# A change to a kernel

A Trainium2 kernel in Tile. Each change is traced through the code before it is run; then its result is given, and at the end why.

## The inputs

From the reference program:

~~~python
D_MODEL = 1024
BATCH = 1
SEQ = 256
DEPTH = 2
CHUNK = 64
Q_BLOCK = 128
N_A_LAYERS = DEPTH // 2
N_B_LAYERS = DEPTH - N_A_LAYERS
DIFF_HEADS = 8
DIFF_HEAD_DIM = D_MODEL // (2 * DIFF_HEADS)
DIFF_V_DIM = 2 * DIFF_HEAD_DIM
SB_HEADS = 16
SB_HEAD_DIM = D_MODEL // SB_HEADS
PEER_HEADS = 8
PEER_N_KEYS = 128
PEER_N_EXPERTS = PEER_N_KEYS * PEER_N_KEYS
PEER_TOPK = 16
PEER_QUERY_DIM = 128
PEER_HALF = PEER_QUERY_DIM // 2
PEER_TOKEN_BLOCK = 128
ROPE_THETA = 10000.0
LN_EPS = 1e-5
RMS_EPS = 1e-5
DEEPNORM_ALPHA = (2.0 * DEPTH) ** 0.25
DEEPNORM_BETA = (8.0 * DEPTH) ** -0.25
DEPTH_2 = 1
N_HEADS = 8
HEAD_DIM = D_MODEL // N_HEADS
ATTN_WIDTH = N_HEADS * HEAD_DIM
ROT_DIM = HEAD_DIM // 4
ROPE_THETA_2 = 500000.0
MOBA_BLOCK = 256
MOBA_TOPK = 3
Q_CHUNK = 32
LRU_WIDTH = D_MODEL
LRU_BLOCKS = 4
LRU_BLOCK_WIDTH = LRU_WIDTH // LRU_BLOCKS
CONV_WIDTH = 4
LRU_C = 8.0
D_FF = 4 * D_MODEL
NORM_EPS = 1e-6
MASK_VALUE = -1e30
_drawn_inputs = setup_inputs
def setup_inputs(seed=0):
    out = dict(first_inputs(seed))
    for name, value in second_inputs(seed + 1).items():
        if name != "x":
            out[name + "_2"] = value
    return out
def setup_inputs(seed=0):
    import zlib
    import numpy as np
    out = dict(_drawn_inputs(seed))
    spreads = {}
    factors = {'subln_g_a': 3.643, 'conv_b_2': 2.686, 'b_rg_a_2': 49.081, 'b_rg_i_2': 23.731}
    for name, (base, spread) in spreads.items():
        noise = np.random.default_rng([zlib.crc32(name.encode()), seed]).standard_normal(out[name].shape)
        drawn = base * np.exp(spread * noise) if base else spread * noise
        out[name] = jnp.asarray(drawn.astype(out[name].dtype))
    for name, factor in factors.items():
        out[name] = (out[name] * factor).astype(out[name].dtype)
    return out
~~~

## The kernel

This version passes the check below. Parts that the changes do not touch are left out, as marked.

~~~python
import math
from contextlib import ExitStack
import numpy as np
import concourse.bass as bass
import concourse.tile as tile
from concourse import mybir
F32 = mybir.dt.float32
F32R = mybir.dt.float32r
F16 = mybir.dt.float16
U16 = mybir.dt.uint16
I32 = mybir.dt.int32
AF = mybir.ActivationFunctionType
ALU = mybir.AluOpType
AX = mybir.AxisListType
P = 128
D = 1024
T = 256
NB = 2
KD = D // P
ALPHA = (2.0 * 2) ** 0.25
NEG = -1e30
LOWEST = -3.4028234663852886e38
GSCALE = 2.0 ** 14
NJ = 4
PARTS = 3
DEFER = 6
ROUTE_US = 1.25
GROUP_US = 1.65
GSPLIT = 112
class Stream:
    def __init__(self, nc, raw, parts, srcs, ahead, split_ahead):
        self.nc, self.raw, self.parts, self.srcs = nc, raw, parts, srcs
        self.ahead, self.split_ahead = ahead, split_ahead
        self.loaded, self.cut, self.used = [], [], 0
        self.own, self.extra = {}, 0
    def load(self, upto):
        while len(self.loaded) < min(upto, len(self.srcs)):
            i = len(self.loaded)
            t = self.raw.tile([P, 1024], F32, tag="raw", name=f"raw{i}")
            self.nc.sync.dma_start(t, self.srcs[i])
            self.loaded.append(t)
    def split(self, upto, oldest):
        while len(self.cut) < min(upto, len(self.srcs)):
# ... lines 44 to 52 left out
            hi = pool.tile([P, 1024], F32R, tag="hi" + n, name=f"hi{i}")
            lo = pool.tile([P, 1024], F32R, tag="lo" + n, name=f"lo{i}")
            self.nc.scalar.copy(hi, raw)
            self.nc.vector.tensor_sub(lo, raw, hi)
            self.loaded[i] = None
            self.cut.append((hi, lo))
    def next(self):
        i = self.used
        self.used += 1
        self.load(i + 1 + self.ahead)
        self.split(i + 1 + self.split_ahead + self.extra, i)
        got = self.cut[i]
        self.cut[i] = None
        return got
    def keep(self, first, count, pool):
        for i in range(self.used + first, self.used + first + count):
            assert i >= len(self.cut)
            self.own[i] = pool
class Background:
    def __init__(self):
        self.live, self.owed, self.taken, self.budget = [], {}, 0, 0.0
    def add(self, gen):
        self.live.append(gen)
    def two_banks(self):
        while self.taken == 2:
            yield
        self.taken += 1
# ... lines 80 to 95 left out
    def drain(self):
        while self.live:
            self.tick()
class Kernel:
    def __init__(self, tc, ctx, a):
# ... lines 101 to 103 left out
        self.const = ctx.enter_context(tc.tile_pool(name="const", bufs=1))
        self.psp = ctx.enter_context(tc.tile_pool(name="psp", bufs=1, space=bass.MemoryType.PSUM))
        self.dram = ctx.enter_context(tc.tile_pool(name="dram", bufs=1, space=bass.MemoryType.DRAM))
        raw = ctx.enter_context(tc.tile_pool(name="raw", bufs=4))
        parts = ctx.enter_context(tc.tile_pool(name="parts", bufs=PARTS))
# ... lines 109 to 111 left out
        self.xh = c.tile([P, KD, T], F32R, tag="xh", name="xh")
        self.xl = c.tile([P, KD, T], F32R, tag="xl", name="xl")
        self.passed = []
        self.jd = c.tile([P, NB, D], F32, tag="jd", name="jd")
        self.eps = {}
        for eps in (1e-5, 1e-6):
            self.eps[eps] = c.tile([P, 1], F32, tag=f"eps{eps}", name=f"eps{eps}")
            self.nc.gpsimd.memset(self.eps[eps], eps)
        self.ident = c.tile([P, P], F32, tag="ident", name="ident")
        self.nc.sync.dma_start(self.ident, a["c_ident"])
    def ps(self, tag):
        self.n += 1
        return self.psp.tile([P, 512], F32, tag=tag, name=f"ps_{tag}{self.n}", bufs={"acc": 4, "h": 2, "m": 2}[tag])
    def mm3(self, out, lh, ll, rh, rl, start, stop):
        mm = self.nc.tensor.matmul
        mm(out, lh, rh, start=start, stop=False)
        mm(out, lh, rl, start=False, stop=False)
        mm(out, ll, rh, start=False, stop=stop)
    def part(self, hi, lo, src):
        self.nc.scalar.copy(hi, src)
        self.nc.vector.tensor_sub(lo, src, hi)
    def proj_t(self, xh, xl, banks="h"):
        hi, lo = self.st.next()
        hi = hi.rearrange("p (k n) -> p k n", k=KD)
        lo = lo.rearrange("p (k n) -> p k n", k=KD)
        o = self.ps(banks)[:, :T]
        for k in range(KD):
            rh, rl = (x[k // 2][:, k % 2] if isinstance(x, tuple) else x[:, k] for x in (xh, xl))
            self.mm3(o, hi[:, k], lo[:, k], rh, rl, k == 0, k == KD - 1)
        return o
    def mm_n(self, acc, xh, xl, hi, lo, start, stop):
        mm = self.nc.tensor.matmul
        for x, w, a, b in ((xh, hi, start, False), (xh, lo, False, False), (xl, hi, False, stop)):
            for half in range(2):
                mm(acc[half], x, w[:, half * 512 : half * 512 + 512], start=a, stop=b)
    def proj_n(self, xh, xl, count, pool, defer, ready=None):
        self.st.keep(count - defer, defer, pool)
        acc, held = None, []
# ... lines 150 to 153 left out
                acc = [[self.ps("acc") for _ in range(2)] for _ in range(NB)]
# ... lines 155 to 168 left out
    def proj_half(self, xh, xl, dst, banks="h"):
        acc = [self.ps(banks) for _ in range(NB)]
        mm = self.nc.tensor.matmul
        for j in range(4):
            hi, lo = self.st.next()
# ... lines 174 to 181 left out
        for b in range(NB):
            self.nc.scalar.copy(dst[:, b], acc[b])
        self.bg.tick()
    def junction(self, first):
        ctx = ExitStack()
        jp = ctx.enter_context(self.tc.tile_pool(name=f"j{self.n}", bufs=1, side="right", reuse_waits="tile"))
        self.n += 1
        self.st.keep(first, NJ, jp)
        return ctx
    def half_pass(self, b, tiles):
        acc = self.ps("h")
# ... lines 193 to 202 left out
        if b:
            for i, ps in enumerate(self.passed):
                self.nc.scalar.copy(self.jd[:, i, :512], ps)
            self.passed = []
    def rsqrt(self, pool, out, v, eps, scale=1.0):
        nc = self.nc
        x, y, z = (pool.tile([P, 1], F32, tag=f"rs_{c}", name=f"rs{c}{self.n}", bufs=2) for c in "xyz")
        self.n += 1
        nc.scalar.activation(y, v, AF.Ln, scale=scale, bias=self.eps[eps])
        nc.scalar.activation(y, y, AF.Exp, scale=-0.5)
        nc.vector.tensor_scalar(x, v, scale, eps, ALU.mult, ALU.add)
        yield
        nc.vector.scalar_tensor_tensor(z, y, y, x, ALU.mult, ALU.mult)
        nc.vector.tensor_scalar(z, z, -0.5, 1.5, ALU.mult, ALU.add)
        nc.vector.tensor_tensor(out, y, z, ALU.mult)
        yield
    def bcast(self, pool, src, tag):
        t = pool.tile([P, D], F32, tag=tag, name=f"{tag}{self.n}")
        self.n += 1
        self.nc.sync.dma_start(t, src.unsqueeze(0).to_broadcast([P, D]))
        return t
    def gains(self, pool, tag, *srcs, late=None):
        t = pool.tile([P, len(srcs), D], F32, tag=tag, name=f"gains{self.n}")
        self.n += 1
        for i, src in enumerate(srcs):
            load = lambda i=i, src=src: self.nc.sync.dma_start(t[:, i], src.unsqueeze(0).to_broadcast([P, D]))
            if late is None:
                load()
            else:
                late.append(load)
        return [t[:, i] for i in range(len(srcs))]
    def transposed(self, b, h, src, dst=None):
        ps = self.ps("m")
        for j in range(4):
            k = h * 4 + j
            self.nc.tensor.transpose(ps[:, j * P : j * P + P], src[:, k * P : k * P + P], self.ident)
        v = ps.rearrange("p (k t) -> p k t", k=4)
        sl = (slice(None), slice(h * 4, h * 4 + 4), slice(b * P, b * P + P))
        xh, xl = dst or (self.xh, self.xl)
        self.part(xh[sl], xl[sl], v)
    def norm(self, pool, b, acc, x, g, beta):
        nc = self.nc
        y = pool.tile([P, D], F32, tag="ln_y", name=f"lny{self.n}", bufs=2)
        st = pool.tile([P, 2, 6], F32, tag="ln_s", name=f"lns{self.n}", bufs=2)
        mv = pool.tile([P, 2], F32, tag="ln_m", name=f"lnm{self.n}", bufs=2)
        r = pool.tile([P, 1], F32, tag="ln_r", name=f"lnr{self.n}", bufs=2)
# ... lines 249 to 264 left out
    def layer_norm(self, pool, acc, x, g, beta, after=None):
        tiles = []
# ... lines 267 to 297 left out
            out += [a["w_rg2"][half], a["w_rg2"][2 + half]]
        out += [w[8 + j] for j in range(8)] + [a["w_ba2"][j] for j in range(8)] + [a["w_bl2"][j] for j in range(8)]
        out += [a["w_out2"][j] for j in range(8)] + [a["w_up2"][j] for j in range(32)] + [a["w_down2"][j] for j in range(32)]
        return out
    def plan_peer(self, layer):
        a = self.a
        return [x[layer, i] for x, n in ((a["peer_w_q"], 8), (a["peer_u"], P), (a["peer_v"], P)) for i in range(n)]
    def layer0(self, pool_x):
        nc, tc, a = self.nc, self.tc, self.a
        with ExitStack() as ctx:
            one = ctx.enter_context(tc.tile_pool(name="l0", bufs=1))
            tctx = ctx.enter_context(ExitStack())
            two = tctx.enter_context(tc.tile_pool(name="l0b", bufs=2))
            nc.scalar.preload_act_table_set("natural_log_exp_and_others")
            xt = one.tile([P, KD, T], F32, tag="xt", name="xt0")
            for i in range(4):
                nc.scalar.dma_start(xt[:, 2 * i : 2 * i + 2], a["xT"][:, 2 * i : 2 * i + 2])
                if i < 2:
                    self.st.load(i + 1)
            for i in range(4):
                sl = (slice(None), slice(2 * i, 2 * i + 2))
                self.part(self.xh[sl], self.xl[sl], xt[sl])
                if i < 2:
                    self.st.split(i + 1, 0)
            cos = one.tile([P, T], F32, tag="cos", name="cos0")
            sin = one.tile([P, T], F32, tag="sin", name="sin0")
            nc.sync.dma_start(cos, a["c_cos"])
            nc.sync.dma_start(sin, a["c_sin"])
            ones = one.tile([P, P], F32, tag="ones", name="ones0")
            nc.gpsimd.memset(ones, 1.0 / P)
            lp = one.tile([P, 4, 64], F32, tag="lp", name="lp0")
            nc.sync.dma_start(lp.rearrange("p a b -> p (a b)"), a["lam"].unsqueeze(0).to_broadcast([P, 256]))
            gcol = one.tile([P, 1], F32, tag="gcol", name="gcol0")
            nc.sync.dma_start(gcol, a["subln"])
            nc.vector.tensor_scalar(gcol, gcol, 0.8, None, ALU.mult)
            lprod = one.tile([P, 2, 64], F32, tag="lprod", name="lprod0")
            ls = one.tile([P, 2], F32, tag="ls", name="ls0")
            lam = one.tile([P, 1], F32, tag="lamc", name="lam0")
            nc.vector.tensor_tensor(lprod, lp[:, 0:4:2], lp[:, 1:4:2], ALU.mult)
            nc.vector.tensor_reduce(ls, lprod, AX.X, ALU.add)
            nc.scalar.activation(ls, ls, AF.Exp)
            nc.vector.tensor_tensor(lam, ls[:, 0:1], ls[:, 1:2], ALU.subtract)
            nc.vector.tensor_scalar(lam, lam, 0.8 - 0.6 * math.exp(0.0), None, ALU.add)
            x = pool_x.tile([P, NB, D], F32, tag="x", name="x0")
            oh = one.tile([P, KD, T], F32R, tag="oh", name="oh0")
            ol = one.tile([P, KD, T], F32R, tag="ol", name="ol0")
            v = self.jd
            halves, past, done = set(), set(), set()
            def rope(o, n):
                z = two.tile([P, T], F32, tag="z", name=f"z{n}")
                sw = two.tile([P, T], F32, tag="sw", name=f"sw{n}", bufs=4)
                mc = two.tile([P, T], F32, tag="mc", name=f"mc{n}", bufs=4)
                r = two.tile([P, T], F32, tag="rr", name=f"rr{n}", bufs=4)
                nc.scalar.copy(z, o)
                nc.vector.tensor_tensor(mc, o, cos, ALU.mult)
                for q in range(4):
                    to, src = slice(32 * q, 32 * q + 32), slice(32 * (q ^ 1), 32 * (q ^ 1) + 32)
                    nc.gpsimd.tensor_tensor(sw[to], z[src], sin[src], ALU.mult)
                yield
                nc.vector.tensor_tensor(r, mc, sw, ALU.add)
                yield r
            def scores(q, k):
                s = [self.ps("acc") for _ in range(2)]
                for qb in range(NB):
                    for m in range(2):
                        rows = slice(64 * m, 64 * m + 64)
                        nc.tensor.matmul(
                            s[m][:, P * qb : P * qb + P * (qb + 1)],
                            q[rows, qb * P : qb * P + P],
                            k[rows, : P * (qb + 1)],
                            start=True,
                            stop=True,
                            tile_position=(64 * m, 0),
                        )
                return s
            def head(h, s):
                blocks = (slice(0, P), slice(P, 3 * P))
                p = two.tile([P, 2, 3 * P], F32, tag="p", name=f"p{h}", bufs=3)
                aa = two.tile([P, 3, P], F32, tag="aa", name=f"aa{h}", bufs=3)
                mx = two.tile([P, 2, 2], F32, tag="mx", name=f"mx{h}", bufs=4)
                sm = two.tile([P, 2, 2], F32, tag="sm", name=f"sm{h}", bufs=4)
                for m in range(2):
                    late = s[m][:64, 64:448].rearrange("p (a b) -> p a b", b=64)[:, 0:5:4]
                    nc.vector.memset(late, NEG)
                    for qb in range(NB):
                        nc.vector.tensor_reduce(mx[:, qb, m : m + 1], s[m][:, blocks[qb]], AX.X, ALU.max)
                nc.vector.tensor_scalar(mx, mx, -0.125, None, ALU.mult)
                yield
                for m in range(2):
                    for qb in range(NB):
                        nc.scalar.activation(
                            p[:, m, blocks[qb]],
                            s[m][:, blocks[qb]],
                            AF.Exp,
                            bias=mx[:, qb, m : m + 1],
                            scale=0.125,
                            accum_out=sm[:, qb, m : m + 1],
                        )
                past.add(h)
                yield
                nc.vector.reciprocal(sm, sm)
                nc.vector.tensor_scalar(sm[:, :, 1], sm[:, :, 1], lam, None, ALU.mult)
                af = aa.rearrange("p a b -> p (a b)")
                for qb in range(NB):
                    c = blocks[qb]
                    nc.vector.tensor_scalar(p[:, 1, c], p[:, 1, c], sm[:, qb, 1:2], None, ALU.mult)
                    nc.vector.scalar_tensor_tensor(af[:, c], p[:, 0, c], sm[:, qb, 0:1], p[:, 1, c], ALU.mult, ALU.subtract)
                yield
                yield from self.bg.two_banks()
                at = self.ps("m")
                for i in range(3):
                    nc.tensor.transpose(at[:, i * P : i * P + P], aa[:, i], self.ident)
                yield
                ast = two.tile([P, 3 * P], F32, tag="ast", name=f"ast{h}", bufs=6)
                nc.scalar.copy(ast, at[:, : 3 * P])
                yield
                while h // 4 not in halves:
                    yield
                yield from self.bg.two_banks()
                o = self.ps("m")[:, :T]
                dv = slice(h * P, h * P + P)
                nc.tensor.matmul(o, v[:, 0, dv], ast[:, :T], start=True, stop=False)
                nc.tensor.matmul(o[:, P:T], v[:, 1, dv], ast[:, T:], start=False, stop=True)
                sq = two.tile([P, T], F32, tag="sq", name=f"sq{h}", bufs=4)
                of = two.tile([P, T], F32, tag="of", name=f"of{h}", bufs=4)
                nc.scalar.activation(sq, o, AF.Square)
                nc.scalar.copy(of, o)
                yield
                yield from self.bg.two_banks()
                ms = self.ps("m")[:, :T]
                nc.tensor.matmul(ms, ones, sq, start=True, stop=True)
                yield
                rs = two.tile([P, T], F32, tag="rs", name=f"rs{h}")
                nc.scalar.activation(rs, ms, AF.Ln, bias=self.eps[1e-5])
                nc.scalar.activation(rs, rs, AF.Exp, scale=-0.5)
                nc.vector.scalar_tensor_tensor(of, of, gcol, rs, ALU.mult, ALU.mult)
                yield
                self.part(oh[:, h], ol[:, h], of)
                done.add(h)
            def chunk(h, parts):
                q, k = (next(r) for r in parts)
                yield
                yield
                self.bg.add(head(h, scores(q, k)))
            def qk_head(h):
                parts = []
                for i in "qk":
                    parts.append(rope(self.proj_t(self.xh, self.xl), f"{i}0{h}"))
                    next(parts[-1])
                    self.bg.tick()
                self.bg.add(chunk(h, parts))
            self.proj_half(self.xh, self.xl, v[:, :, :512])
            halves.add(0)
            nc.sync.dma_start(x, a["x"].rearrange("(b p) d -> p b d", p=P))
            for h in range(KD):
                qk_head(h)
            self.proj_half(self.xh, self.xl, v[:, :, 512:])
            halves.add(1)
            gb, bb = self.gains(one, "xt", a["ln_g"][0, 0], a["ln_b"][0, 0])
            j = self.junction(KD)
            acc = self.proj_n(oh, ol, KD, one, 3, lambda k: k in done and len(past) == 8)
            tctx.close()
            two = tctx.enter_context(tc.tile_pool(name="l0n", bufs=1, reuse_waits="tile"))
            self.layer_norm(two, acc, x, gb, bb)
            j.close()
            return x
    def layer1(self, spill):
        nc, tc, a = self.nc, self.tc, self.a
        mm = nc.tensor.matmul
        with ExitStack() as ctx:
            one = ctx.enter_context(tc.tile_pool(name="l1", bufs=1))
            tctx = ctx.enter_context(ExitStack())
            two = tctx.enter_context(tc.tile_pool(name="l1b", bufs=2))
            nc.scalar.preload_act_table_set("natural_log_exp_and_others")
            W = 3 * P
            mask = one.tile([P, W], F32, tag="mask", name="mask1")
            nc.sync.dma_start(mask, a["c_mask1"])
            tri = one.tile([P, 2, P], F32, tag="tri", name="tri1")
            nc.sync.dma_start(tri, a["c_tri"])
            oh = one.tile([P, KD, T], F32R, tag="oh", name="oh1")
            ol = one.tile([P, KD, T], F32R, tag="ol", name="ol1")
            x = one.tile([P, NB, D], F32, tag="x", name="x1")
            halves, past, done = set(), set(), set()
            def head(c, hh, z):
                n = f"1{c}{hh}"
                f32 = lambda t: two.tile([P, W], F32, tag=t, name=t + n)
                zm = two.tile([P, W], F32, tag="zm", name="zm" + n, bufs=4)
                nc.vector.tensor_tensor(zm, z[:, :W], mask, ALU.add)
                yield
                e = f32("e")
                nc.scalar.activation(e, zm, AF.Abs)
                nc.scalar.activation(e, e, AF.Exp, scale=-1.0)
                nc.scalar.activation(e, e, AF.Ln, bias=1.0)
                yield
                sp = f32("sp")
                nc.vector.scalar_tensor_tensor(sp, zm, 0.0, e, ALU.max, ALU.add)
                yield
                r = self.ps("acc")
                mm(r[:, :W], tri[:, 0], sp, start=True, stop=False)
                mm(r[:, P : 2 * P], tri[:, 1], sp[:, 2 * P :], start=False, stop=True)
                yield
                w = two.tile([P, W], F32, tag="w", name="w" + n, bufs=10)
                nc.vector.tensor_tensor(w, zm, r[:, :W], ALU.subtract)
                yield
                nc.scalar.activation(w, w, AF.Exp)
                past.add((c, hh))
                yield
                while c // 4 not in halves:
                    yield
                yield from self.bg.two_banks()
                o = self.ps("m")[:, :T]
                v, dv = self.jd, slice(c * P, c * P + P)
                mm(o, v[:, 0, dv], w[:, :T], start=True, stop=False)
                mm(o[:, P:T], v[:, 1, dv], w[:, T:], start=False, stop=True)
                yield
                rows = slice(64 * hh, 64 * hh + 64)
                self.part(oh[rows, c], ol[rows, c], o[rows])
                done.add((c, hh))
            def chunk(c, k, q):
                zs = [self.ps("acc") for _ in range(2)]
                for hh in range(2):
                    r = slice(64 * hh, 64 * hh + 64)
                    mm(zs[hh][:, :T], k[r, :P], q[r], start=True, stop=True, tile_position=(64 * hh, 0))
                for hh in range(2):
                    r = slice(64 * hh, 64 * hh + 64)
                    mm(zs[hh][:, T:W], k[r, P:], q[r, P:], start=True, stop=True, tile_position=(64 * hh, 0))
                for hh in range(2):
                    self.bg.add(head(c, hh, zs[hh]))
                yield
            halves.add(0)
            nc.sync.dma_start(x, spill)
            for c in range(KD):
                k, q = (two.tile([P, T], F32, tag=t, name=f"{t}1{c}") for t in "kq")
                nc.scalar.copy(k, self.proj_t(self.xh, self.xl))
                self.bg.tick()
                nc.scalar.activation(q, self.proj_t(self.xh, self.xl), AF.Copy, scale=0.125)
                self.bg.tick()
                self.bg.add(chunk(c, k, q))
            self.proj_half(self.xh, self.xl, self.jd[:, :, 512:])
            halves.add(1)
            gb = self.bcast(one, a["ln_g"][1, 0], "lng")
            bb = self.bcast(one, a["ln_b"][1, 0], "lnb")
            j = self.junction(KD)
            acc = self.proj_n(oh, ol, KD, one, 4, lambda c: {(c, 0), (c, 1)} <= done and len(past) == 16)
            tctx.close()
            two = tctx.enter_context(tc.tile_pool(name="l1n", bufs=1, reuse_waits="tile"))
            self.layer_norm(two, acc, x, gb, bb)
            j.close()
            nc.sync.dma_start(spill, x)
    def peer(self, layer, spill, begin):
        nc, tc, a = self.nc, self.tc, self.a
        mm = nc.tensor.matmul
        H = self.dram.tile([P, P, T], F32, tag="H", name=f"H{layer}", bufs=1)
        gctx, lctx, rctx = ExitStack(), ExitStack(), ExitStack()
        G = []
        hl, ring = [], self.jd.rearrange("p a d -> p (a d)")
        def fetch(upto):
            while len(hl) < min(upto, P // 2):
                n = len(hl)
                c = n % 3 * 512
                hl.append(ring[:, c : c + 512].rearrange("p (a t) -> p a t", a=2))
                nc.scalar.dma_start(hl[n], H[:, 2 * n : 2 * n + 2])
        with ExitStack() as ctx:
            one = ctx.enter_context(tc.tile_pool(name=f"u1{layer}", bufs=1))
            two = ctx.enter_context(tc.tile_pool(name=f"u2{layer}", bufs=2))
            rp = rctx.enter_context(tc.tile_pool(name=f"r{layer}", bufs=1, side="right"))
            iota = one.tile([P, P], F16, tag="iota", name=f"iota{layer}")
            iotak = rp.tile([P, 16, 8], F16, tag="iotak", name=f"iotak{layer}")
            sk = rp.tile([P, 8, P], F32, tag="sk", name=f"sk{layer}")
            nc.sync.dma_start(sk.rearrange("p h n -> p (h n)"), a["sub_keys"][layer])
            nc.sync.dma_start(iota, a["c_iota"])
            nc.sync.dma_start(iotak, a["c_iotak"])
            IX = [rp.tile([P, 2, 16, 8], U16, tag=f"ix{b}", name=f"ix{layer}{b}") for b in range(NB)]
            PO = [rp.tile([P, 16, 8], U16, tag=f"po{b}", name=f"po{layer}{b}") for b in range(NB)]
            GS = [rp.tile([P, 16, 8], F32, tag=f"gs{b}", name=f"gs{layer}{b}") for b in range(NB)]
            twice = lambda v: v.rearrange("p (t r) -> p t r", r=2)
            *IDT, GH, GL = (twice(ring[:, 1024 + 256 * i : 1280 + 256 * i].bitcast(F16)) for i in range(4))
            halves = {0}
            def top16(vals, idx, src, w):
                nc.vector.max(vals[:, :8], src)
                nc.vector.max_index(idx[0], vals[:, :8], src)
                nc.vector.match_replace(w, vals[:, :8], src, LOWEST)
                nc.vector.max(vals[:, 8:], w)
                nc.vector.max_index(idx[1], vals[:, 8:], w)
            scores = {}
            def score():
                for h in range(8):
                    while h // 4 not in halves or len(scores) > 1:
                        yield
                    ps = self.ps("m")
                    for b in range(NB):
                        nc.tensor.transpose(ps[:, b * P : b * P + P], self.jd[:, b, h * P : h * P + P], self.ident)
                    yield
                    qt = rp.tile([P, T], F32, tag="qt", name=f"qt{layer}{h}", bufs=2)
                    nc.scalar.copy(qt, ps[:, :T])
                    yield
                    sc = [self.ps("acc") for _ in range(2)]
                    for b in range(NB):
                        t = slice(b * P, b * P + P)
                        for c in range(2):
                            r = slice(64 * c, 64 * c + 64)
                            mm(sc[c][:, t], qt[r, t], sk[r, h], start=True, stop=True, tile_position=(64 * c, 0))
                    yield
                    scores[h] = sc
            def routing():
                for h in range(8):
                    while h not in scores:
                        yield
                    sc = scores[h]
                    for b in range(NB):
                        vt = rp.tile([P, 2, 16], F32, tag="vt", name=f"vt{layer}{h}{b}")
                        scr = rp.tile([P, 512], F32, tag="scr", name=f"scr{layer}{h}{b}")
                        w, cf = scr[:, :256], scr[:, 256:]
                        for c in range(2):
                            top16(vt[:, c], (IX[b][:, c, :8, h], IX[b][:, c, 8:, h]), sc[c][:, b * P : b * P + P], w[:, c * P : c * P + P])
                            yield 1.0
                        nc.vector.tensor_tensor(
                            cf.rearrange("p (a b) -> p a b", a=16),
                            vt[:, 0].unsqueeze(2).to_broadcast([P, 16, 16]),
                            vt[:, 1].unsqueeze(1).to_broadcast([P, 16, 16]),
                            ALU.add,
                        )
                        gs = rp.tile([P, 16], F32, tag="gs16", name=f"gs16{layer}{h}{b}")
                        nc.vector.max(gs[:, :8], cf)
                        nc.vector.max_index(PO[b][:, :8, h], gs[:, :8], cf)
                        nc.vector.match_replace(w, gs[:, :8], cf, LOWEST)
                        yield 1.34
                        nc.vector.max(gs[:, 8:], w)
                        nc.vector.max_index(PO[b][:, 8:, h], gs[:, 8:], w)
                        nc.vector.tensor_copy(GS[b][:, :, h], gs)
                        if b:
                            del scores[h]
                        yield 0.75
                for b in range(NB):
                    gm = rp.tile([P, 1, 8], F32, tag="gm", name=f"gm{layer}{b}")
                    nc.vector.tensor_copy(gm, GS[b][:, 0:1])
                    nc.vector.tensor_tensor(GS[b], GS[b], gm.to_broadcast([P, 16, 8]), ALU.subtract)
                yield
                for b in range(NB):
                    nc.scalar.activation(GS[b], GS[b], AF.Exp)
                yield
                for b in range(NB):
                    sm = rp.tile([P, 8], F32, tag="gsum", name=f"gsum{layer}{b}")
                    nc.vector.tensor_reduce(sm, GS[b].rearrange("p j h -> p h j"), AX.X, ALU.add)
                    nc.vector.reciprocal(sm, sm)
                    nc.vector.tensor_tensor(GS[b], GS[b], sm.unsqueeze(1).to_broadcast([P, 16, 8]), ALU.mult)
                    ids = []
                    for c in range(2):
                        pu = rp.tile([P, 16, 8], U16, tag="pu", name=f"pu{layer}{b}{c}")
                        pf = rp.tile([P, 16, 8], F16, tag="pf", name=f"pf{layer}{b}{c}")
                        xf = rp.tile([P, 16, 8], F16, tag="xf", name=f"xf{layer}{b}{c}")
                        if c == 0:
                            nc.vector.tensor_scalar(pu, PO[b], 4, None, ALU.logical_shift_right)
                        else:
                            nc.vector.tensor_scalar(pu, PO[b], 15, None, ALU.bitwise_and)
                        nc.vector.tensor_copy(pf, pu)
                        nc.vector.tensor_copy(xf, IX[b][:, c])
                        idf = rp.tile([P, 16, 8], F32, tag=f"idf{c}", name=f"idf{layer}{b}{c}")
                        yield 0.5
                        for k in (0, 8):
                            e = rp.tile([P, 8, 16, 8], F16, tag="scr", name=f"e{layer}{b}{c}{k}")
                            full = [P, 8, 16, 8]
                            nc.vector.tensor_tensor(
                                e,
                                iotak[:, k : k + 8].unsqueeze(2).to_broadcast(full),
                                pf.unsqueeze(1).to_broadcast(full),
                                ALU.is_equal,
                            )
                            nc.vector.tensor_tensor(e, e, xf[:, k : k + 8].unsqueeze(2).to_broadcast(full), ALU.mult)
                            yield 1.2
                            for n in (4, 2, 1):
                                nc.vector.tensor_tensor(e[:, :n], e[:, :n], e[:, n : 2 * n], ALU.add)
                            if k == 0:
                                nc.vector.tensor_copy(idf, e[:, 0])
                            else:
                                nc.vector.tensor_tensor(idf, idf, e[:, 0], ALU.add)
                            yield 0.8
# ... lines 675 to 684 left out
                    gsc = rp.tile([P, P], F32, tag="gsc", name=f"gsc{layer}{b}")
# ... lines 686 to 691 left out
                for c, first, end in ((gctx, GSPLIT, P), (lctx, 0, GSPLIT)):
                    gp = c.enter_context(tc.tile_pool(name=f"g{layer}{first}", bufs=1, side="right"))
                    G.append((gp.tile([P, end - first, T], F32, tag="G", name=f"G{layer}{first}"), first, end))
                oh = {}
                for q in range(T // 4 + 2):
                    if q < T // 4:
                        t = slice(4 * q, 4 * q + 4)
                        full = [P, 4, P // 2, 2]
                        oh1 = one.tile(full, F16, tag="oh1", name=f"oh1{layer}{q}")
                        oh[q] = two.tile([P, 3, 4, P], F16, tag="oh3", name=f"oh3{layer}{q}", bufs=3)
# ... lines 702 to 708 left out
                    if q >= 2:
                        g, o = q - 2, oh.pop(q - 2)
                        ps = self.ps("acc")
                        for j in range(4):
                            out = ps[:, j * P : j * P + P]
                            mm(out, o[:, 0, j], o[:, 1, j], start=True, stop=False)
                            mm(out, o[:, 0, j], o[:, 2, j], start=False, stop=True)
                        for gt, first, end in G:
                            nc.scalar.activation(
# ... lines 718 to 726 left out
            hp = ctx.enter_context(tc.tile_pool(name=f"u3{layer}", bufs=2))
            def store(i):
                if i in hs:
                    nc.sync.dma_start(H[:, 2 * i : 2 * i + 2], hs.pop(i))
# ... lines 731 to 733 left out
            for i in range(P):
                o = self.proj_t(self.xh, self.xl)
                if i % 2 == 0:
                    hs[i // 2] = hp.tile([P, 2, T], F32, tag="hs", name=f"hs{layer}{i}")
# ... lines 738 to 746 left out
        with ExitStack() as ctx:
            vx = ctx.enter_context(tc.tile_pool(name=f"vx{layer}", bufs=1, reuse_waits="tile"))
            vctx = ctx.enter_context(ExitStack())
            two = vctx.enter_context(tc.tile_pool(name=f"v2{layer}", bufs=3, reuse_waits="tile"))
# ... lines 751 to 753 left out
            def weigh():
                i = len(wl)
                fetch(i // 2 + 3)
                w = ring[:, 1536 + i % 2 * T : 1536 + (i % 2 + 1) * T]
                pool, n = (two, "") if i < last else (lp, str(i))
                wh, wo = (pool.tile([P, T], F32R, tag=t + n, name=f"{t}{layer}{i}") for t in ("wh", "wo"))
                g, first, _ = G[0 if i >= GSPLIT else 1]
                nc.vector.tensor_tensor(w, g[:, i - first], hl[i // 2][:, i % 2], ALU.mult)
                wl.append((wh, wo))
                return wh, wo, w
            for i in range(2):
                self.part(*weigh())
            nc.scalar.preload_act_table_set("natural_log_exp_and_others")
            acc = [[self.ps("acc") for _ in range(2)] for _ in range(NB)]
            held = []
            for i in range(P):
                if i == GSPLIT:
                    lctx.close()
                    j = self.junction(P - i)
                    lp = lctx.enter_context(tc.tile_pool(name=f"ln{layer}", bufs=1, side="right", reuse_waits="tile"))
# ... lines 774 to 777 left out
                if i == P // 2:
                    xr = vx.tile([P, NB, D], F32, tag="xr", name=f"xr{layer}")
# ... lines 780 to 784 left out
                if more:
                    self.part(*more)
                wh, wo = wl[i]
                for b in range(NB):
# ... lines 789 to 797 left out
            tp = ctx.enter_context(tc.tile_pool(name=f"n{layer}", bufs=1, reuse_waits="tile"))
# ... lines 799 to 803 left out
    def mean_square(self, pool, out, halves, eps):
        nc = self.nc
        junk = pool.tile([P, 512], F32, tag="ms_j", name=f"msj{self.n}", bufs=2)
        ss = pool.tile([P, 2], F32, tag="ms_s", name=f"mss{self.n}", bufs=2)
        for h in range(2):
            nc.scalar.activation(junk, halves[h], AF.Square, accum_out=ss[:, h : h + 1])
        yield
        nc.vector.tensor_tensor(ss[:, 0:1], ss[:, 0:1], ss[:, 1:2], ALU.add)
        yield from self.rsqrt(pool, out, ss[:, 0:1], eps, 1.0 / D)
    def pre_norm(self, pool, x, gain):
        nc = self.nc
        r = pool.tile([P, 1], F32, tag="pn_r", name=f"pnr{self.n}", bufs=2)
        u = pool.tile([P, D], F32, tag="ln_y", name=f"pnu{self.n}", bufs=2)
# ... lines 817 to 826 left out
    def post_norm(self, pool, acc, x, gain, out=None):
        nc = self.nc
        r = pool.tile([P, 1], F32, tag="qn_r", name=f"qnr{self.n}", bufs=2)
        u = pool.tile([P, D], F32, tag="qn_u", name=f"qnu{self.n}", bufs=2)
# ... lines 831 to 841 left out
    def softplus_neg(self, pool, out, lam):
        nc = self.nc
        e, y, y2, acc = (pool.tile([P, KD], F32, tag=f"sp_{c}", name=f"sp_{c}") for c in ("e", "y", "y2", "a"))
# ... lines 845 to 859 left out
    def block2(self, spill):
        nc, tc, a = self.nc, self.tc, self.a
        mm = nc.tensor.matmul
        outer = ExitStack()
        keep = outer.enter_context(tc.tile_pool(name="b2o", bufs=1))
        with ExitStack() as ctx:
            one = ctx.enter_context(tc.tile_pool(name="b2", bufs=1))
            two = ctx.enter_context(tc.tile_pool(name="b2b", bufs=2))
            W = 3 * P
            kn = one.tile([P, NB, D], F32, tag="kn", name="kn2")
            rr, aa = ([one.tile([P, 2, T], F32, tag=f"{t}{i}", name=f"{t}{i}2") for i in range(4)] for t in ("rr", "aa"))
            gl, ii, xc, gg, ga = (one.tile([P, KD, T], F32, tag=t, name=t + "2") for t in ("gl", "ii", "xc", "gg", "ga"))
            cos = one.tile([P, NB, 16], F32, tag="cos", name="cos2")
            sin = one.tile([P, NB, 16], F32, tag="sin", name="sin2")
            nc.sync.dma_start(cos, a["c_cos2"])
            nc.sync.dma_start(sin, a["c_sin2"])
            cv = one.tile([P, KD, 8], F32, tag="cv", name="cv2")
            nc.sync.dma_start(cv, a["cols2"])
            mask = one.tile([P, W], F32, tag="mask", name="mask2")
            nc.sync.dma_start(mask, a["c_mask2"])
            qk = [self.jd, kn]
            v = keep.tile([P, NB, D], F32, tag="vh", name="v2")
            ah = one.tile([P, KD, T], F32R, tag="ah", name="ah2")
            al = one.tile([P, KD, T], F32R, tag="al", name="al2")
            blocks = (slice(0, P), slice(P, W))
            finished, gated, gelus, lru_out = set(), set(), set(), []
            def rope(t, half):
                for b in range(NB):
                    z = t[:, b, half * 512 : half * 512 + 512].rearrange("p (h d) -> p h d", h=4)
                    x1, x2 = z[:, :, :16], z[:, :, 16:32]
                    c, s = (y[:, b : b + 1].to_broadcast([P, 4, 16]) for y in (cos, sin))
                    m = [one.tile([P, 4, 16], F32, tag=f"rm{j}", name=f"rm{j}{self.n}{b}") for j in range(4)]
                    for o, (i, j) in zip(m, ((x1, c), (x2, s), (x2, c), (x1, s))):
                        nc.vector.tensor_tensor(o, i, j, ALU.mult)
                    nc.vector.tensor_tensor(x1, m[0], m[1], ALU.subtract)
                    nc.vector.tensor_tensor(x2, m[2], m[3], ALU.add)
                self.n += 1
            def head(h):
                n = f"2{h}"
                d = slice(h * P, h * P + P)
                pt = self.ps("acc")
                for i in range(2):
                    for b in range(NB):
                        c = (2 * i + b) * P
                        nc.tensor.transpose(pt[:, c : c + P], qk[i][:, b, d], self.ident)
                yield
                th = two.tile([P, 2, T], F32, tag="th", name="th" + n)
                nc.scalar.copy(th.rearrange("p a b -> p (a b)"), pt)
                yield
                s = self.ps("acc")
                for qb in range(NB):
                    q, k = slice(qb * P, qb * P + P), slice(0, (qb + 1) * P)
                    mm(s[:, blocks[qb]], th[:, 0, q], th[:, 1, k], start=True, stop=True)
                yield
                sm = two.tile([P, W], F32, tag="sm", name="sm" + n)
                p = two.tile([P, W], F32, tag="p", name="p" + n)
                mx = two.tile([P, 2], F32, tag="mx", name="mx" + n)
                su = two.tile([P, 2], F32, tag="su", name="su" + n)
                nc.vector.tensor_tensor(sm, s[:, :W], mask, ALU.add)
                scale = P ** -0.5
                for qb in range(NB):
                    nc.vector.tensor_reduce(mx[:, qb : qb + 1], sm[:, blocks[qb]], AX.X, ALU.max)
                nc.vector.tensor_scalar(mx, mx, -scale, None, ALU.mult)
                yield
                for qb in range(NB):
                    nc.scalar.activation(
                        p[:, blocks[qb]], sm[:, blocks[qb]], AF.Exp, bias=mx[:, qb : qb + 1], scale=scale, accum_out=su[:, qb : qb + 1]
                    )
                yield
                nc.vector.reciprocal(su, su)
                for qb in range(NB):
                    nc.vector.tensor_scalar(p[:, blocks[qb]], p[:, blocks[qb]], su[:, qb : qb + 1], None, ALU.mult)
                yield
                yield
                yield from self.bg.two_banks()
                at = self.ps("m")
                for i in range(3):
                    c = slice(i * P, i * P + P)
                    nc.tensor.transpose(at[:, c], p[:, c], self.ident)
                yield
                pt = two.tile([P, W], F32, tag="pt", name="pt" + n)
                nc.scalar.copy(pt, at[:, :W])
                yield
                yield from self.bg.two_banks()
                o = self.ps("m")[:, :T]
                mm(o, v[:, 0, d], pt[:, :T], start=True, stop=False)
                mm(o[:, P:T], v[:, 1, d], pt[:, T:], start=False, stop=True)
                yield
                self.part(ah[:, h], al[:, h], o)
                finished.add(h)
            def lru():
                decay = one.tile([P, KD], F32, tag="decay", name="decay2")
                lam = one.tile([P, KD], F32, tag="lam", name="lam2")
# ... lines 953 to 958 left out
                for i in range(4 + 3):
# ... lines 960 to 972 left out
                    if 0 <= i - 2 < 4:
                        sq[i - 2] = two.tile([P, 2, T], F32, tag="m2", name=f"m2{i - 2}")
# ... lines 975 to 985 left out
                for i in range(4 + 2):
# ... lines 987 to 993 left out
                    if i >= 2:
                        lh, ll = (one.tile([P, 2, T], F32R, tag=f"{t}{i - 2}", name=f"l{t}{i}") for t in ("rr", "aa"))
                        self.part(lh, ll, xc[:, pairs[i - 2]])
                        lru_out.append((lh, ll))
                    if 0 <= i - 1 < 4:
# ... lines 999 to 1001 left out
            def heads():
                for h in range(8):
                    self.bg.add(head(h))
                    yield
                    yield
            def project(dst, c):
                nc.scalar.copy(dst[:, c], self.proj_t(self.xh, self.xl))
            for dst in (qk[0], qk[1], v):
                for half in range(2):
# ... lines 1011 to 1016 left out
            for half in range(2):
                ch = one.tile([P, 4, T], F32R, tag="ch", name=f"ch{half}")
                cl = one.tile([P, 4, T], F32R, tag="cl", name=f"cl{half}")
                for j in range(4):
                    c = half * 4 + j
                    o = self.proj_t(self.xh, self.xl)
                    xp = two.tile([P, T + 3], F32, tag="xp", name=f"xp{c}")
                    nc.gpsimd.memset(xp[:, :3], 0.0)
                    nc.scalar.copy(xp[:, 3:], o)
                    y = xc[:, c]
                    nc.scalar.activation(y, o, AF.Identity, scale=cv[:, c, 3:4], bias=cv[:, c, 4:5])
# ... lines 1028 to 1030 left out
                    for dst in (ga, gl):
                        project(dst, c)
                        if dst is ga:
                            self.part(ch[:, j], cl[:, j], y)
                        self.bg.tick()
                nc.scalar.preload_act_table(AF.Sigmoid)
# ... lines 1037 to 1066 left out
            xp = outer.enter_context(tc.tile_pool(name="b2x", bufs=1, side="right"))
            x = xp.tile([P, NB, D], F32, tag="x", name="x2")
            nc.sync.dma_start(x, spill)
            gains = self.gains(xp, "gains", a["attn_post_norm_2"][0], a["mlp_pre_norm_2"][0])
            mh = keep.tile([P, KD, T], F32R, tag="vh", name="mh2")
            ml = keep.tile([P, KD, T], F32R, tag="vl", name="ml2")
            for c in range(KD + 1):
                if c < KD:
                    o = self.proj_t(*zip(*lru_out), "acc")
                if c:
                    self.part(mh[:, c - 1], ml[:, c - 1], gl[:, c - 1])
                if c < KD:
                    nc.vector.tensor_tensor(gl[:, c], o, gl[:, c], ALU.mult)
                    nc.vector.tensor_tensor(gl[:, c], gl[:, c], ya[:, c], ALU.add)
        with ExitStack() as ctx:
            two = ctx.enter_context(tc.tile_pool(name="b2n", bufs=1, reuse_waits="tile"))
            late = ctx.enter_context(tc.tile_pool(name="b2d", bufs=1, reuse_waits="tile"))
# ... lines 1084 to 1098 left out
        with ExitStack() as ctx:
            one = ctx.enter_context(tc.tile_pool(name="mlp", bufs=1))
            two = ctx.enter_context(tc.tile_pool(name="mlpb", bufs=2))
            F = 32
            uh = one.tile([P, F, T], F32R, tag="uh", name="uh2")
            ul = one.tile([P, F, T], F32R, tag="ul", name="ul2")
            x = one.tile([P, NB, D], F32, tag="x", name="x3")
            nc.sync.dma_start(x, spill)
            gain = self.bcast(one, a["mlp_post_norm_2"][0], "gain")
            r0 = one.tile([P, NB, 512], F32, tag="r0", name="r0")
            squares = []
            for c in range(4, F + 1):
# ... lines 1111 to 1119 left out
                if squares:
                    self.part(uh[:, c - 1], ul[:, c - 1], squares.pop())
                if c < F:
                    r = two.tile([P, T], F32, tag="r", name=f"r{c}")
# ... lines 1124 to 1129 left out
def body(tc, a, stop="all"):
    nc = tc.nc
    with ExitStack() as ctx:
        ctx.enter_context(tc.manual_schedule())
        k = Kernel(tc, ctx, a)
        with tc.tile_pool(name="xa", bufs=1) as px:
# ... lines 1136 to 1139 left out
            spill = k.dram.tile([P, NB, D], F32, tag="xs", name="xs")
# ... lines 1141 to 1149 left out
        def begin(pool, late):
            (pre,) = k.gains(pool, "pre", a["attn_pre_norm_2"][0], late=late)
            return lambda temps, x: lambda b: k.pre_norm(temps, x[:, b], pre)
# ... lines 1153 to 1157 left out
def layout(i):
# ... lines 1159 to 1163 left out
    def cols(w):
        return np.ascontiguousarray(w.reshape(KD, P, -1, P).transpose(2, 1, 0, 3)).reshape(-1, P, KD * P)
    def rows(w):
        return np.ascontiguousarray(w.reshape(-1, P, D))
    def halves(w):
        return np.ascontiguousarray(w.reshape(4, 2, P, 2, 512).transpose(3, 0, 2, 1, 4)).reshape(8, P, D)
# ... lines 1170 to 1179 left out
    r["c_cos"] = np.ascontiguousarray(np.tile(np.cos(ang).T, (4, 1))).astype(f)
    r["c_sin"] = np.ascontiguousarray(np.concatenate([np.sin(ang).T, -np.sin(ang).T] * 2)).astype(f)
    r["c_ident"] = np.eye(P, dtype=f)
    r["c_iota"] = np.tile(np.arange(P).reshape(1, P), (P, 1)).astype(np.float16)
    r["c_iotak"] = np.tile(np.repeat(np.arange(16), 8).reshape(1, 16, 8), (P, 1, 1)).astype(np.float16)
# ... lines 1185 to 1191 left out
    r["c_mask1"] = np.concatenate([strict, np.zeros((P, P), f), strict], 1)
    r["c_tri"] = np.stack([(k >= q).astype(f), np.ones((P, P), f)], 1)
    w = i["w_in_2"][0]
    r["w_qkv2"] = np.concatenate([halves(w[:, j * D : (j + 1) * D]) for j in range(3)])
# ... lines 1196 to 1218 left out
def kernel(**inputs):
    import concourse.bacc as bacc
    from concourse.bass_utils import run_bass_kernel_spmd
    nc = bacc.Bacc("TRN2", target_bir_lowering=False, num_devices=1)
    arrays = {k: np.ascontiguousarray(v) for k, v in layout({k: np.asarray(v) for k, v in inputs.items()}).items()}
    a = {k: nc.dram_tensor(k, v.shape, mybir.dt.from_np(v.dtype), kind="ExternalInput").ap() for k, v in arrays.items()}
    a["out"] = nc.dram_tensor("out", (T, D), F32, kind="ExternalOutput").ap()
    with tile.TileContext(nc) as tc:
        body(tc, a)
    r = run_bass_kernel_spmd(nc, [arrays], core_ids=[0])
    return r.results[0]["out"].reshape(1, T, D)
~~~

## The check

Each version is built for the chip and then run in the instruction-level simulator with its race detector on. The run must end, and the outputs must be finite and agree with the reference within bounds. A version can fail by a data race, a semaphore race, a deadlock, NaN or inf, wrong values, a read of memory that it has not written, or a refusal by the build. The simulator fills memory that was never written with NaN and refuses most reads of bytes that still belong to an earlier tile. Tile gives a tile its slot at its first write; tiles of one tag take their slots in the order in which the code first writes them, while other ready work may be reordered; a deadlock over slots is found when the kernel is built.

## Change 1, to the kernel above

~~~diff
--- before.py
+++ after.py
@@ -472,8 +472,10 @@
             W = 3 * P
             mask = one.tile([P, W], F32, tag="mask", name="mask1")
             nc.sync.dma_start(mask, a["c_mask1"])
-            tri = one.tile([P, 2, P], F32, tag="tri", name="tri1")
-            nc.sync.dma_start(tri, a["c_tri"])
+            tri = one.tile([P, 2, P], F32R, tag="tri", name="tri1")
+            tri_in = one.tile([P, 2, P], F32, tag="tri_in", name="tri_in1")
+            nc.sync.dma_start(tri_in, a["c_tri"])
+            nc.scalar.copy(tri, tri_in)
             oh = one.tile([P, KD, T], F32R, tag="oh", name="oh1")
             ol = one.tile([P, KD, T], F32R, tag="ol", name="ol1")
             x = one.tile([P, NB, D], F32, tag="x", name="x1")
@@ -492,9 +494,14 @@
                 sp = f32("sp")
                 nc.vector.scalar_tensor_tensor(sp, zm, 0.0, e, ALU.max, ALU.add)
                 yield
+                sh, sl = (two.tile([P, W], F32R, tag=t, name=t + n) for t in ("sh", "sl"))
+                self.part(sh, sl, sp)
+                yield
                 r = self.ps("acc")
-                mm(r[:, :W], tri[:, 0], sp, start=True, stop=False)
-                mm(r[:, P : 2 * P], tri[:, 1], sp[:, 2 * P :], start=False, stop=True)
+                mm(r[:, :W], tri[:, 0], sh, start=True, stop=False)
+                mm(r[:, :W], tri[:, 0], sl, start=False, stop=False)
+                mm(r[:, P : 2 * P], tri[:, 1], sh[:, 2 * P :], start=False, stop=False)
+                mm(r[:, P : 2 * P], tri[:, 1], sl[:, 2 * P :], start=False, stop=True)
                 yield
                 w = two.tile([P, W], F32, tag="w", name="w" + n, bufs=10)
                 nc.vector.tensor_tensor(w, zm, r[:, :W], ALU.subtract)
~~~

### Trace

1. The diff, hunk by hunk.
- Hunk 1: `tri` becomes F32R, [128, 2, 128]. A new tile `tri_in`, F32, same shape, in pool `one`, is loaded from `a["c_tri"]`, and `nc.scalar.copy(tri, tri_in)` fills `tri`.
- Hunk 2, first part: new tags `sh` and `sl`, F32R [128, 384], in pool `two` (bufs=2), filled by `self.part(sh, sl, sp)`, with one new `yield` after it.
- Hunk 2, second part: two matmuls into the `acc` bank `r` become four, with operands `sh` and `sl`.

2. Is `tri` written before its first read and exact? The DMA goes from F32 DRAM to F32 `tri_in`, so it does not cast, and the sync queue may carry it. The copy is an ACT write to SBUF. `c_tri` is `(k >= q)` beside `np.ones`, so its values are 0 and 1 and survive any rounding. Tile puts the waits between DMA, copy and matmul. This closes on `nc.scalar.copy(tri, tri_in)`.

3. Are `sh` and `sl` legal and complete? `part` runs `self.nc.scalar.copy(hi, src)` and then `tensor_sub(lo, src, hi)`. Both cover all 384 columns, in SBUF, starting at partition 0. Both matmul operands are F32R, so the dtypes of a pair agree. The names `sh1{c}{hh}` and `sl1{c}{hh}` are distinct, and the tiles exist before any read.

4. Does the accumulation into `r` hold? The first matmul has `start=True` over columns 0 to 383 of one bank; the Trainium skill's PSUM page says this clears the bits of the whole bank over the written quadrants and then sets those of the written columns. The `sl` matmul adds to all 384. The two with `tri[:, 1]` add to columns 128 to 255, which were already written. The group uses one bank of 512 fp32 and has no second start. The sum is tri·sh + tri·sl, which is tri·sp to about the precision of the split, so the values hold.

5. Is there space? `tri_in` adds 1024 bytes per partition; `sh` and `sl` add 2 × 2 × 1536 = 6144 bytes. The total is not formed here. No finding rests on it.

6. The new `yield` shifts the later stages of each head by one turn. The body of `tick` is left out. The printed use is that `two_banks` lets two takers through and makes the others yield, which fits a tick that moves every live generator one step. `layer1` ticks twice per trip and then adds `chunk(c, k, q)`. Number the ticks 2c (after k) and 2c+1 (after q). Chunk c issues its `zs` at 2c+2 and adds its heads. If heads first run on the following tick, the old stages are: zm at 2c+3, e at 2c+4, sp at 2c+5, r at 2c+6, w at 2c+7. The new ones are: sp at 2c+5, split at 2c+6, r at 2c+7, w at 2c+8. If heads start in the tick that adds them, all stages move down by one together and the distances stay.

7. Do the `acc` banks (4) still suffice? At 2c+6, chunk c+2 writes two z tiles. At 2c+7, heads of c write two r tiles, and the z tiles of c+2 are read in the same tick. At 2c+8 the r tiles are read by the `w` subtraction while chunk c+3 writes two z tiles. At most 2 + 2 = 4 are open, in either order. This closes by count.

8. Do the two-buffer tags suffice? `e` of c is written at 2c+4, last read at 2c+5, next written at 2c+6. `sp` is written at 2c+5, read by `part` at 2c+6, next written at 2c+7. `sh` and `sl` are written at 2c+6, read by PE at 2c+7, next written at 2c+8. Two tiles per chunk fit two slots. `w` has 10: even if all four chunks with `c // 4` equal to 1 were waiting on `while c // 4 not in halves` together, they would hold 8.

9. Does `zm`, with `bufs=4`, suffice? Its last reader is `nc.vector.tensor_tensor(w, zm, r[:, :W], ALU.subtract)`, after the new yield.
- Old code, c=0: zm(0) written at tick 3, zm(1) at 5, zm(2) at 7; w(0) at 7. With older heads stepped first, w(0) is issued before zm(2), so the two slots of chunk 0 are freed in time, with none to spare.
- New code: zm(0) at 3 takes slots 0 and 1, zm(1) at 5 takes 2 and 3, zm(2) at 7 wants a fifth and sixth. The `w` subtractions of chunk 0 come at 8.
So the add that writes zm(2), a VectorE instruction, is issued before the subtraction that frees its slot.

10. Could the subtraction overtake it? Both are on `nc.vector`, and the Trainium skill's PSUM page says that queue is strict FIFO, so execution cannot reorder them. The builder might reorder them before issue, but `body` enters `tc.manual_schedule()`, whose name and the kernel's hand-placed yields point to program order being kept. Under that order zm(2) waits on the release of zm(0), which needs w(0), which stands behind zm(2) on the same engine: a cycle. The chain of w(0) itself, r(0) from `sh` and `sl` of chunk 0, does not need zm(2); only queue order closes the cycle. A builder that moved w(0) ahead would escape.

11. Is there relief from the loop's ends? Chunk 2 is reached in the middle of `for c in range(KD)`, with KD = 8, well before `proj_half`, and `tctx.close()` comes later still. No drain stands between ticks 3 and 8 in the printed loop.

12. Weighing: arithmetic, operands, PSUM flags, `acc` banks and the new tags close. The one fault is the lifetime of `zm`, lengthened by one tick against four slots that were already exactly full, at the third chunk. It rests on a tick moving each head one step and on the manual order being kept. The forecast is a slot deadlock, found when the kernel is built.

Verdict before the run: it deadlocks (chance of passing: 18 in 100).

### Result

The version deadlocked.

~~~text
DeadlockException: Deadlock detected!
Tile zm120_11151 (needed by I-11152, InstTensorTensor from kernel.py::487) is waiting for a slot of tag 'zm' of pool 'l1b' (bufs=4); all of that tag's slots are held by zm100_10957, zm101_10959, zm110_11045, zm111_11047.
Tile raw314_11333 (needed by I-11334, InstDMACopy from kernel.py::40) is waiting for a slot of tag 'raw' of pool 'raw' (bufs=4); all of that tag's slots are held by raw310_11105, raw311_11157, raw312_11215, raw313_11269.
Tile ps_acc330_11209 (needed by I-11211, InstMatmult from kernel.py::527) is waiting for a slot of tag 'acc' of pool 'psp' (bufs=4); all of that tag's slots are held by ps_acc324_11099, ps_acc325_11100, ps_acc327_11137, ps_acc328_11142.
If the tiles on a line above must be live at the same time, raise bufs= for their tag or give some of them another tag.
  line 1233, in kernel: with tile.TileContext(nc) as tc:
~~~

## Trying a fix

Step 9 found this fault: `zm120` is waiting at line 487 while `zm100`, `zm101`, `zm110` and `zm111` hold all four slots. The `yield` after `self.part(sh, sl, sp)` set it off. Removing it restores the old lifetime without the 3072 bytes per partition that `bufs=6` would add.

~~~diff
--- before.py
+++ after.py
@@ -497,5 +497,4 @@
                 sh, sl = (two.tile([P, W], F32R, tag=t, name=t + n) for t in ("sh", "sl"))
                 self.part(sh, sl, sp)
-                yield
                 r = self.ps("acc")
                 mm(r[:, :W], tri[:, 0], sh, start=True, stop=False)
~~~

The `w` subtraction of chunk 0 returns to the turn in which the kernel above issued it, before `zm120`, so four slots suffice again. `sh` and `sl` are written and read within one turn, ordered by Tile's waits, and the `acc` order is the old one. The remaining risk is space: `tri_in`, `sh` and `sl` still add 7168 bytes per partition, against a total that is not formed here. That is moderate, since the build reported only slots. Chance of passing: 88 in 100.

The patched version passed the check.

The run confirms that the four `zm` slots suffice once the extra turn is gone, that the 7168 added bytes fit, and that the split's values hold. It was not run on a chip. The patch cures the fault and keeps the whole F32R split; it gives up only the turn between `part` and the `tri` matmuls, in which other work could be issued. `zm` still has no slot to spare.

## Why change 1 failed

The rule: a tag deadlocks the build when all its slots are held and the next tile's first write stands, in an order that is kept, ahead of an instruction that must be issued before a slot can be released. It comes from Tile giving a slot at the first write and from the order that the kernel keeps by hand. Before the change the older chunk's `w` subtraction was issued in the same turn as the newer chunk's `zm` add, and ahead of it. The new `yield` moved the subtraction one turn later, behind that add on `nc.vector`. The `acc` and `raw` waits are likely consequences of that stall.

On a chip. The build stops while the instructions are being ordered, so no program exists and nothing reaches a chip.

The trace in hindsight. The forecast was right, by the right cause, and step 9 decided it. Steps 6, 9 and 10 rested on the left-out body of `tick`, taken to move each head one stage, and on a reading of `tc.manual_schedule()`; the message and the patched version bear both out. Step 7's count of four `acc` banks holds while ticks advance. The patched version settles the doubt on space (step 5), since it keeps all the new tiles, and agrees with the reference, which settles the split's accuracy (step 4). It does not test step 8's timing of `sh` and `sl` with the extra turn, because there the split and its matmuls share one turn.

To carry over. When a change inserts a stage into software-pipelined generators, recount for each tag how many tiles are live between first write and last read, since a tag with exactly enough slots, as `zm` had here, can deadlock the build.
